# A change to a kernel

A Trainium2 kernel in Tile. Each change is traced through the code before it is run; then its result is given, and at the end why.

## The inputs

From the reference program:

~~~python
D_MODEL = 2048
BATCH = 1
SEQ = 256
DEPTH = 2
N_MIXERS = 2
N_RET_LAYERS = (DEPTH + 1) // 2
N_MLA_LAYERS = DEPTH // 2
RET_QK_DIM = 256
RET_HEADS = D_MODEL // RET_QK_DIM
RET_V_DIM = 2 * RET_QK_DIM
RET_QK = RET_HEADS * RET_QK_DIM
RET_VD = RET_HEADS * RET_V_DIM
RET_IN = 2 * RET_QK + 2 * RET_VD
RET_CHUNK = 128
MLA_NOPE = 128
MLA_ROPE = 64
MLA_V = 128
MLA_HEADS = D_MODEL // MLA_V
MLA_Q_LORA = D_MODEL // 4
MLA_KV_LORA = 512
MLA_IN = MLA_Q_LORA + MLA_KV_LORA + MLA_ROPE
MLA_Q_BLOCK = 128
D_FF = -(-8 * D_MODEL // (3 * 256)) * 256
ROPE_THETA = 10000.0
NORM_EPS = 1e-6
POS_OFFSET_MAX = 4096
kernel_name = "hybrid_retention_mla_swiglu_sandwich"
_drawn_inputs = setup_inputs
def setup_inputs(seed: int = 0) -> dict:
    key = jax.random.key(seed)
    ks = jax.random.split(key, 17)
    f32 = jnp.float32
    def w(k, shape, fan_in):
        return jax.random.normal(k, shape, f32) * (fan_in ** -0.5)
    def gain(k, shape):
        return 1.0 + 0.02 * jax.random.normal(k, shape, f32)
    x = jax.random.normal(ks[0], (BATCH, SEQ, D_MODEL), f32)
    positions = (jnp.arange(SEQ, dtype=jnp.int32)[None, :]
                 + jax.random.randint(ks[1], (BATCH, 1), 0, POS_OFFSET_MAX, dtype=jnp.int32))
    return {
        "x": x,
        "positions": positions,
        "norm_mix_pre": gain(ks[2], (DEPTH, D_MODEL)),
        "norm_mix_post": gain(ks[3], (DEPTH, D_MODEL)),
        "norm_ffn_pre": gain(ks[4], (DEPTH, D_MODEL)),
        "norm_ffn_post": gain(ks[5], (DEPTH, D_MODEL)),
        "ret_w_in": w(ks[6], (N_RET_LAYERS, D_MODEL, RET_IN), D_MODEL),
        "ret_gn_g": gain(ks[7], (N_RET_LAYERS, RET_VD)),
        "ret_w_out": w(ks[8], (N_RET_LAYERS, RET_VD, D_MODEL), RET_VD),
        "mla_w_in": w(ks[9], (N_MLA_LAYERS, D_MODEL, MLA_IN), D_MODEL),
        "mla_g_q": gain(ks[10], (N_MLA_LAYERS, MLA_Q_LORA)),
        "mla_g_kv": gain(ks[11], (N_MLA_LAYERS, MLA_KV_LORA)),
        "mla_w_uq": w(ks[12], (N_MLA_LAYERS, MLA_Q_LORA, MLA_HEADS * (MLA_NOPE + MLA_ROPE)), MLA_Q_LORA),
        "mla_w_ukv": w(ks[13], (N_MLA_LAYERS, MLA_KV_LORA, MLA_HEADS * (MLA_NOPE + MLA_V)), MLA_KV_LORA),
        "mla_w_out": w(ks[14], (N_MLA_LAYERS, MLA_HEADS * MLA_V, D_MODEL), MLA_HEADS * MLA_V),
        "ffn_w_gu": w(ks[15], (DEPTH, D_MODEL, 2 * D_FF), D_MODEL),
        "ffn_w_down": w(ks[16], (DEPTH, D_FF, D_MODEL), D_FF),
    }
def setup_inputs(seed=0):
    import zlib
    import numpy as np
    out = dict(_drawn_inputs(seed))
    spreads = {}
    factors = {'norm_ffn_post': 3.124, 'mla_g_q': 5.276, 'mla_g_kv': 3.812}
    for name, (base, spread) in spreads.items():
        noise = np.random.default_rng([zlib.crc32(name.encode()), seed]).standard_normal(out[name].shape)
        drawn = base * np.exp(spread * noise) if base else spread * noise
        out[name] = __import__('jax').numpy.asarray(drawn.astype(out[name].dtype))
    for name, factor in factors.items():
        out[name] = (out[name] * factor).astype(out[name].dtype)
    return out
~~~

## The kernel

This version passes the check below. Parts that the changes do not touch are left out, as marked.

~~~python
import math
from contextlib import ExitStack
import concourse.bass as bass
import concourse.tile as tile
from concourse import mybir
from concourse._compat import with_exitstack
F32 = mybir.dt.float32
F32R = mybir.dt.float32r
I32 = mybir.dt.int32
AF = mybir.ActivationFunctionType
ALU = mybir.AluOpType
PSUM = bass.MemoryType.PSUM
P = 128
SEQ = 256
D = 2048
DT = D // P
NT = SEQ // P
EPS = 1e-6
RH, RK, RV = 8, 256, 512
FF = 5632
AH, NOPE, ROPE, AV = 16, 128, 64, 128
QD = NOPE + ROPE
LORA = 512
NF_R, NF_M = RK // 2, ROPE // 2
NF = NF_R + NF_M
G_MIX, G_FFN, G_GN, G_Q, G_KV = 0, 32, 64, 96, 100
NG = 104
GU_SEVENS = (3, 4)
DN_SEVENS = (2, 5, 8, 11, 14, 17)
RTO_SEVENS = (2, 6, 10)
QK_SEVENS, VG_SEVENS = 2, 3
C_INV, C_ID, C_MASK, C_TWICE = 0, NF, NF + P, NF + 3 * P
C_DEC = C_TWICE + ROPE
NC = C_DEC + RH * 3 * P
MAGIC = 1.5 * 2.0**23
def _split_two_pi():
    parts, rest = [], 2.0 * math.pi
    for _ in range(3):
        unit = 2.0 ** (math.floor(math.log2(rest)) - 11)
        part = math.floor(rest / unit) * unit
        parts.append(part)
        rest -= part
    return parts
@with_exitstack
def trunk(
    ctx: ExitStack,
    tc: tile.TileContext,
    x: bass.AP,
    pos: bass.AP,
    gains: bass.AP,
    consts: bass.AP,
    g_mix_post: bass.AP,
    g_ffn_post: bass.AP,
    ret_qk: bass.AP,
    ret_vg: bass.AP,
    ret_out: bass.AP,
    mla_c: bass.AP,
    mla_kr: bass.AP,
    mla_up: bass.AP,
    mla_out: bass.AP,
    w_gu: bass.AP,
    w_down: bass.AP,
    out: bass.AP,
):
    nc = tc.nc
    nc.scalar.preload_act_table_set("silu_and_others")
    sb = ctx.enter_context(tc.tile_pool(name="sb", bufs=1))
    ps = ctx.enter_context(tc.tile_pool(name="ps", bufs=1, space=PSUM))
    def mm_bank(name):
        return ps.tile([P, 512], F32, tag="mm", bufs=6, name=name)
    def misc_bank(name):
        return ps.tile([P, 512], F32, tag="misc", bufs=2, name=name)
    junk = sb.tile([P, 512], mybir.dt.bfloat16, tag="junk", name="junk")
# ... lines 74 to 76 left out
    def use(n):
        for _ in range(n):
            nc.tensor.matmul(warm, idle[:, 0:P], idle, start=True, stop=True)
    use(7)
    xs = sb.tile([P, NT, D], F32, tag="xs", name="xs")
    cst = sb.tile([P, C_DEC], F32, tag="cst", name="cst")
    gcol = sb.tile([P, NG], F32, tag="gcol", name="gcol")
    pos_i = sb.tile([P, NT], I32, tag="posi", name="pos_i")
# ... lines 85 to 90 left out
    mhalf = sb.tile([P, 8], F32, tag="mhalf", name="mhalf")
    nc.vector.memset(mhalf, -0.5)
    def small(n, tag, bufs, name):
        return sb.tile([P, n], F32, tag=tag, bufs=bufs, name=name)
    def rsqrt(v, n, tag, bufs, name):
        r = small(n, tag, bufs, name)
        nc.gpsimd.tensor_tensor(out=r, in0=v, in1=mhalf[:, 0:n], op=ALU.pow)
        return r
    def squares(src, acc):
        n = src.shape[-1]
        nc.scalar.activation(out=junk[:, 0:n], in_=src, func=AF.Square, accum_out=acc)
    steps, order = [0], [0]
    todo = []
    def later(k, fn):
        order[0] += 1
        todo.append((steps[0] + k, order[0], fn))
    def step():
        steps[0] += 1
        while True:
            due = sorted(x for x in todo if x[0] < steps[0])
            if not due:
                return
            todo.remove(due[0])
            due[0][2]()
    cos_t = sb.tile([P, NT, NF], F32, tag="cos", name="cos_t")
    sin_t = sb.tile([P, NT, NF], F32, tag="sin", name="sin_t")
    def rotary_tables():
        with tc.tile_pool(name="rot", bufs=1) as rp:
            posf = rp.tile([P, NT], F32, name="posf")
            nc.vector.tensor_copy(out=posf, in_=pos_i)
            ang = rp.tile([P, NT, NF], F32, tag="rot", bufs=7, name="ang")
# ... lines 122 to 125 left out
            def rounded(src, scale, name):
                a = rp.tile([P, NT, NF], F32, tag="rot", bufs=7, name=f"{name}_a")
                nc.vector.tensor_scalar(
                    a, src, scalar1=scale, scalar2=MAGIC, op0=ALU.mult, op1=ALU.add
                )
                b = rp.tile([P, NT, NF], F32, tag="rot", bufs=7, name=f"{name}_b")
                nc.vector.tensor_scalar(b, a, scalar1=-MAGIC, scalar2=None, op0=ALU.add)
                return b
            k = rounded(ang, 1.0 / (2.0 * math.pi), "k")
            kh = rounded(k, 1.0 / 4096.0, "kh")
            kl = rp.tile([P, NT, NF], F32, tag="rot", bufs=7, name="kl")
# ... lines 137 to 140 left out
            for n, part in enumerate(_split_two_pi()):
                for m, (count, factor) in enumerate(((kh, 4096.0), (kl, 1.0))):
                    nxt = rp.tile([P, NT, NF], F32, tag="rot", bufs=7, name=f"r{n}{m}")
# ... lines 144 to 148 left out
            rc = rp.tile([P, NT, NF], F32, tag="rot", bufs=7, name="rc")
            nc.vector.tensor_scalar(rc, r, scalar1=lim, scalar2=-lim, op0=ALU.min, op1=ALU.max)
            ra = rp.tile([P, NT, NF], F32, tag="rot", bufs=7, name="ra")
            nc.vector.scalar_tensor_tensor(
                out=ra, in0=rc, scalar=-1.0, in1=rc, op0=ALU.mult, op1=ALU.max
            )
            rb = rp.tile([P, NT, NF], F32, tag="rot", bufs=7, name="rb")
# ... lines 156 to 160 left out
    tp7 = ctx.enter_context(tc.tile_pool(name="tp7", bufs=1))
    wp = ctx.enter_context(tc.tile_pool(name="wp", bufs=1))
    RAW, WB, MV = 4, 5, 6
    def split(hi, lo, src, g=None):
        if g is None:
            nc.scalar.copy(out=hi, in_=src)
            nc.vector.tensor_sub(out=lo, in0=src, in1=hi.bitcast(F32))
        else:
            nc.scalar.activation(out=hi, in_=src, func=AF.Copy, scale=g)
            nc.vector.scalar_tensor_tensor(
                out=lo, in0=src, scalar=g, in1=hi.bitcast(F32), op0=ALU.mult, op1=ALU.subtract
            )
    def weights(load, parts, name):
        raw = wp.tile([P, 1024], F32, tag="raw", bufs=RAW, name=f"{name}_raw")
        load(raw)
        hi = wp.tile([P, 1024], F32R, tag="whi", bufs=WB, name=f"{name}_hi")
        lo = wp.tile([P, 1024], F32R, tag="wlo", bufs=WB, name=f"{name}_lo")
        for a, n, g in parts:
            split(hi[:, a : a + n], lo[:, a : a + n], raw[:, a : a + n], g)
        return hi, lo, raw
    def gain(col, kt):
        return None if col is None else gcol[:, col + kt : col + kt + 1]
    def left_sums(a00, a01, a10, a11, sums, hi, lo):
        nc.vector.tensor_sub(out=sums[:, 0], in0=a10, in1=a11)
        nc.vector.tensor_sub(out=sums[:, 1], in0=sums[:, 0], in1=a00)
        nc.vector.tensor_sub(out=sums[:, 2], in0=a00, in1=a10)
        nc.vector.tensor_add(out=sums[:, 3], in0=sums[:, 1], in1=a01)
        split(hi, lo, sums)
    def right_sums(raw0, raw1, name):
# ... lines 190 to 192 left out
        ta = tp7.tile([P, 1024], F32, tag="tsum", bufs=2, name=f"{name}_ta")
        tb = tp7.tile([P, 1024], F32, tag="tsum", bufs=2, name=f"{name}_tb")
# ... lines 195 to 199 left out
        for both, src, n in ((ta, (1, 3), "a"), (tb, (2, 4), "b")):
            hi = wp.tile([P, 1024], F32R, tag="whi", bufs=WB, name=f"{name}_t{n}hi")
            lo = wp.tile([P, 1024], F32R, tag="wlo", bufs=WB, name=f"{name}_t{n}lo")
# ... lines 203 to 209 left out
    ):
        cols = [(0, 512), (512, 512)]
        if banks is None:
            banks = [[mm_bank(f"{name}_b{t}{c}") for c in range(2)] for t in range(NT)]
        else:
            cols = banks[1]
            banks = banks[0]
# ... lines 217 to 219 left out
        def product(bank, a, b):
            for i, j in ((0, 0), (0, 1), (1, 0)):
                plan.append(("mm", bank, lambda a=a, i=i: a()[i], lambda b=b, j=j: b()[j]))
        def run(t, kt, cs):
            for i, j in ((0, 0), (0, 1), (1, 0)):
                for c in cs:
                    a, n = cols[c]
                    plan.append((
                        "mm", (t, c), lambda kt=kt, c=c, i=i: lhs(kt, t, c)[i],
                        lambda kt=kt, a=a, n=n, j=j: w[kt][j][:, a : a + n],
                    ))
        def runs(t, some, by_bank):
            if by_bank:
                for c in range(2):
                    for kt in some:
                        run(t, kt, (c,))
                    if t == 1 and c == 0 and between is not None:
                        plan.append(("do", lambda: between(banks)))
            else:
                for kt in some:
                    run(t, kt, (0, 1))
        def load_one(kt):
            step()
            w[kt] = load(kt, True) if kt % 2 == 0 and kt // 2 in sevens else load(kt)
        def sums(p):
            w["t", p] = right_sums(w[2 * p][2], w[2 * p + 1][2], f"{name}_w{p}")
        def m_banks():
            for i, bank in ((1, mm_bank), (6, mm_bank), (5, misc_bank), (7, misc_bank)):
                ms[i] = bank(f"{name}_m{i}")
        def seven(p, final):
            k0, k1 = 2 * p, 2 * p + 1
            def b(kt, c):
                return lambda: tuple(x[:, c * 512 : (c + 1) * 512] for x in w[kt][:2])
# ... lines 253 to 258 left out
            }
            for i in (1, 6, 5, 7, 2, 3, 4) if final else (1, 2, 3, 5, 7, 6, 4):
                product(*m[i])
        parts = {}
        def combine():
            def kept(n):
                return wp.tile([P, 512], F32, tag="mv", bufs=MV, name=f"{name}_mv{n}")
            m1, u, v = kept(0), kept(1), kept(2)
            nc.scalar.copy(out=m1, in_=ms[1])
            nc.vector.tensor_add(out=u, in0=ms[6], in1=m1)
            nc.vector.tensor_add(out=v, in0=ms[7], in1=u)
            nc.vector.tensor_sub(out=u, in0=ms[5], in1=u)
            x = tp7.tile([P, 1024], F32, tag="tsum", bufs=2, name=f"{name}_mx")[:, 0:512]
            nc.vector.tensor_sub(out=x, in0=ms[5], in1=v)
            parts.update({(0, 0): m1, (0, 1): u, (1, 0): v, (1, 1): x})
        def add(t, c):
            src = parts[t, c]
            nc.vector.tensor_tensor(out=banks[t][c], in0=banks[t][c], in1=src, op=ALU.add)
        def adds(t):
            for c in range(2):
                plan.append(("add", (t, c), lambda c=c: add(t, c)))
        sevens = sorted(sevens)
        after = 2 * sevens[-1] + 2 if sevens else kts
        held = [[], []]
        for kt in range(kts):
# ... lines 284 to 304 left out
            pairs = after <= kt < after + 4 and kt % 2 == after % 2
            if last or lead <= kt + 1 < kts - max(skew - 1, 0) and not pairs:
                runs(1, held[1], last and skew > 1)
                held[1] = []
        carry_out(plan, banks, cols, ms)
        return banks
    def carry_out(plan, banks, cols, ms):
        begun, added = set(), {}
        ends = {}
        for n, e in enumerate(plan):
            if e[0] == "add":
                added[e[1]] = added.get(e[1], 0) + 1
            elif e[0] == "mm":
                ends[e[1], added.get(e[1], 0)] = n
        added = {}
        for n, e in enumerate(plan):
            if e[0] == "do":
                e[1]()
            elif e[0] == "add":
                e[2]()
                added[e[1]] = added.get(e[1], 0) + 1
            else:
                bank = e[1]
                out = banks[bank[0]][bank[1]][:, 0 : cols[bank[1]][1]] if isinstance(bank, tuple) else ms[bank]
                nc.tensor.matmul(
                    out, e[2](), e[3](), start=bank not in begun,
# ... lines 331 to 333 left out
    def first_sevens(lhs, kts, w, g, name, n, left):
# ... lines 335 to 337 left out
        plan = []
        raw1, t2, wt, last = {}, {}, {}, {}
        def mm(bank, a, b):
            for i, j in ((0, 0), (0, 1), (1, 0)):
                plan.append(("mm", bank, lambda i=i: a()[i], lambda j=j: b()[j]))
        def parts(nm):
            hi = wp.tile([P, 1024], F32R, tag="whi", bufs=WB, name=f"{name}_{nm}hi")
            lo = wp.tile([P, 1024], F32R, tag="wlo", bufs=WB, name=f"{name}_{nm}lo")
            return hi, lo
        def half(x, i):
            return tuple(y[:, i * 512 : (i + 1) * 512] for y in x)
        def begin(p):
            step()
            raw = wp.tile([P, 1024], F32, tag="raw", bufs=RAW, name=f"{name}_s0")
            nc.sync.dma_start(out=raw, in_=w[g, 2 * p])
            step()
            raw1[p] = r1 = sb.tile([P, 1024], F32, tag="y4", bufs=4, name=f"{name}_s1")
            nc.sync.dma_start(out=r1, in_=w[g, 2 * p + 1])
            b00, b01, b11 = raw[:, 0:512], raw[:, 512:1024], r1[:, 512:1024]
            ta = tp7.tile([P, 1024], F32, tag="tsum", bufs=2, name=f"{name}_ta")
            t2[p] = wp.tile([P, 512], F32, tag="mv", bufs=MV, name=f"{name}_t2")
            b, a = parts("b"), parts("a")
            nc.vector.tensor_add(out=ta[:, 0:512], in0=b00, in1=b01)
            nc.vector.tensor_add(out=t2[p], in0=ta[:, 0:512], in1=b11)
            split(*half(b, 0), b00)
            split(*half(b, 1), t2[p])
            nc.vector.tensor_add(out=ta[:, 512:1024], in0=b01, in1=b11)
            split(*a, ta)
            wt["b", p], wt["a", p] = b, a
        def rest(p):
            wt["c", p] = parts("c")
            split(*wt["c", p], raw1[p])
        def fourth(p):
            if p % 2 == 0:
                last[0] = parts("d")
            nc.vector.tensor_add(out=t2[p], in0=t2[p], in1=raw1[p][:, 0:512])
            wt["d", p] = half(last[0], p % 2)
            split(*wt["d", p], t2[p])
        kept = {}
        def copy_first():
            kept["m1"] = wp.tile([P, 512], F32, tag="mv", bufs=MV, name=f"{name}_mv0")
            nc.scalar.copy(out=kept["m1"], in_=banks[0][0])
        def sum_u():
            kept["u"] = wp.tile([P, 512], F32, tag="mv", bufs=MV, name=f"{name}_mv1")
            nc.vector.tensor_add(out=kept["u"], in0=banks[0][1], in1=kept["m1"])
        def sum_v():
            nc.vector.tensor_tensor(out=banks[1][0], in0=banks[1][0], in1=kept["u"], op=ALU.add)
            nc.scalar.copy(out=kept["m1"], in_=banks[1][0])
        def sum_c01():
            nc.vector.tensor_tensor(out=banks[0][1], in0=banks[1][1], in1=kept["u"], op=ALU.subtract)
        def sum_c11():
            nc.vector.tensor_tensor(out=banks[1][1], in0=banks[1][1], in1=kept["m1"], op=ALU.subtract)
        def s(p, i):
            return lambda: tuple(x[:, i] for x in left(p))
        for p in range(n):
            k0, k1 = 2 * p, 2 * p + 1
            plan.append(("do", lambda p=p: begin(p)))
            mm((0, 0), lambda k0=k0: lhs(k0, 0, 0), lambda p=p: half(wt["b", p], 0))
            if p == n - 1:
                plan.append(("add", (0, 0), copy_first))
            mm((0, 1), s(p, 1), lambda p=p: half(wt["b", p], 1))
            if p == n - 1:
                plan.append(("do", sum_u))
            mm((1, 0), s(p, 2), lambda p=p: half(wt["a", p], 1))
            if p == n - 1:
                plan.append(("add", (1, 0), sum_v))
            mm((1, 1), s(p, 0), lambda p=p: half(wt["a", p], 0))
        plan.append(("add", (0, 1), sum_c01))
        plan.append(("add", (1, 1), sum_c11))
        for p in range(n):
            plan.append(("do", lambda p=p: rest(p)))
            mm((0, 0), lambda p=p: lhs(2 * p + 1, 0, 0), lambda p=p: half(wt["c", p], 0))
        for p in range(n):
            mm((0, 1), s(p, 3), lambda p=p: half(wt["c", p], 1))
        for p in range(n):
            plan.append(("do", lambda p=p: fourth(p)))
            mm((1, 0), lambda p=p: lhs(2 * p + 1, 1, 0), lambda p=p: wt["d", p])
        tiles = {}
        def one(kt):
            step()
            tiles[kt] = load(kt)
        for kt in range(2 * n, kts):
            plan.append(("do", lambda kt=kt: one(kt)))
            for t in range(NT):
                for i, j in ((0, 0), (0, 1), (1, 0)):
                    for c in range(2):
                        plan.append((
                            "mm", (t, c), lambda kt=kt, t=t, c=c, i=i: lhs(kt, t, c)[i],
                            lambda kt=kt, c=c, j=j: tiles[kt][j][:, c * 512 : (c + 1) * 512],
                        ))
        carry_out(plan, banks, cols, {})
        return banks
    def tile_load(w, g, name, halves=0):
        def load(kt, first_half=False):
            n = 512 if kt < halves or first_half else 1024
            def dma(raw):
                for a in range(0, 1024, 512 if kt < halves else 1024):
                    m = 512 if kt < halves else 1024
                    nc.sync.dma_start(out=raw[:, a : a + m], in_=w[g, kt, :, a : a + m])
            parts = [(a, n, None) for a in range(0, 512 if first_half else 1024, n)]
            return weights(dma, parts, f"{name}_w{kt}")
        return load
    hp = ctx.enter_context(tc.tile_pool(name="hp", bufs=1))
    hT = hp.tile([P, DT, 2, NT, P], F32R, tag="hT", name="hT")
    PIECES = ((0, 2), (2, 2), (4, 4), (8, 4), (12, 4))
    watch = [None]
    def watched(pairs):
        made, held, tiles = {}, {}, [None]
        def seen(t, k0, n, part):
            for p in range(pairs):
                if k0 <= 2 * p < k0 + n:
                    held[t, p] = part[:, 2 * p - k0], part[:, 2 * p - k0 + 1]
                    if (1 - t, p) in held:
                        f, hi, lo = tiles[0](len(made))
                        left_sums(*held[0, p], *held[1, p], f, hi, lo)
                        made[p] = hi, lo
        watch[0] = seen
        return made, tiles
    def norm_piece(t, i, ssq, col):
        k0, n = PIECES[i]
        tp = misc_bank(f"htp{t}{i}")
        for j in range(n):
            nc.tensor.transpose(
                tp[:, j * P : (j + 1) * P], xs[:, t, (k0 + j) * P : (k0 + j + 1) * P], ident
            )
        ks = slice(k0, k0 + n)
        part = wp.tile([P, 512], F32, tag="mv", bufs=MV, name=f"hx{t}{i}")
        part = part[:, 0 : n * P].rearrange("p (j q) -> p j q", j=n)
        nc.vector.tensor_tensor(
            out=part, in0=tp[:, 0 : n * P].rearrange("p (j q) -> p j q", j=n),
            in1=gcol[:, col + k0 : col + k0 + n][:, :, None].to_broadcast([P, n, P]), op=ALU.mult,
        )
        split(hT[:, ks, 0, t, :], hT[:, ks, 1, t, :], part)
        if watch[0] is not None:
            watch[0](t, k0, n, part)
        later(1, lambda: squares(xs[:, t, k0 * P : (k0 + n) * P], ssq[:, i : i + 1]))
    def rms(ssq, n, tag, name):
        s = small(1, "s1", 4, f"{name}_s")
        nc.vector.tensor_reduce(out=s, in_=ssq, axis=mybir.AxisListType.X, op=ALU.add)
        v = small(1, "v1", 4, f"{name}_v")
        nc.vector.tensor_scalar(v, s, scalar1=1.0 / n, scalar2=EPS, op0=ALU.mult, op1=ALU.add)
        return rsqrt(v, 1, tag, 4, f"{name}_r")
    def h_lhs(kt, t, c):
        return hT[:, kt, 0, t, :], hT[:, kt, 1, t, :]
    rx_next = [None] * NT
    gu_next = [None]
    NEXT = ((1, 0, 2), (3, 1, 0), (3, 1, 1), (4, 1, 2), (5, 0, 3), (6, 1, 3), (8, 0, 4), (9, 1, 4))
    def next_input(make, ssq, name, col):
        def piece(t, i):
            make(t, i)
            norm_piece(t, i, ssq[t], col)
            if i == len(PIECES) - 1:
                later(2, lambda: rx_next.__setitem__(t, rms(ssq[t], D, "rx", f"{name}{t}")))
        return piece
    def closing(act, kts, w, g_post, col, name, gain_tile, skew=4, sevens=(), sums=None):
# ... lines 493 to 497 left out
        def parted(half, b):
            ah = wp.tile([P, 2, NT, P], F32R, tag="ah", bufs=3, name=f"{name}_ah")
            al = wp.tile([P, 2, NT, P], F32R, tag="al", bufs=3, name=f"{name}_al")
            a = act(2 * b, 2)
            split(ah, al, a)
            parts[half, b] = ah, al
            if b in sevens:
                f, hi, lo = sums()
                left_sums(a[:, 0, 0], a[:, 1, 0], a[:, 0, 1], a[:, 1, 1], f, hi, lo)
                parts["s", half, b] = hi, lo
        def update(t, k0, n):
            sl = slice(k0 * P, (k0 + n) * P)
            nc.vector.scalar_tensor_tensor(
                out=xs[:, t, sl], in0=yg[t, k0 // 8][:, k0 % 8 * P : (k0 % 8 + n) * P], scalar=r[t], in1=xs[:, t, sl],
                op0=ALU.mult, op1=ALU.add,
            )
        def finish(t):
            for c in range(4):
                sl = slice(c * 512, (c + 1) * 512)
                update(t, 4 * c, 4)
                nc.sync.dma_start(out=ov[:, t, sl], in_=xs[:, t, sl])
        if not last:
            nxt = [small(len(PIECES), "nxt", 4, f"{name}_nx{t}") for t in range(NT)]
            piece = next_input(lambda t, i: update(t, *PIECES[i]), nxt, f"{name}_x", col)
        parted(0, 0)
        for half in range(2):
            def lhs(kt, t, c):
                ah, al = parts[half, kt // 2]
                return ah[:, kt % 2, t, :], al[:, kt % 2, t, :]
            slices = tile_load(w, half, f"{name}{half}")
            def load(kt, *first_half):
                if kt == 8:
                    gp[0] = gain_tile(f"{name}_gp")
                    nc.sync.dma_start(
                        out=gp[0], in_=g_post[half * 1024 : (half + 1) * 1024].partition_broadcast(P)
                    )
                if kt % 2 == 0:
                    if kt + 2 < kts:
                        parted(half, kt // 2 + 1)
                    elif half == 0:
                        parted(1, 0)
                return slices(kt, *first_half)
            def stats(banks, t):
                for c in range(2):
                    col = half * 2 + c
                    squares(banks[t][c], ssq[t][:, col : col + 1])
                    if col == 2:
# ... lines 545 to 558 left out
            def scaled(banks, t):
                yg[t, half] = y = sb.tile([P, 1024], F32, tag="y4", bufs=4, name=f"{name}_y{t}")
                for c in range(2):
                    sl = slice(c * 512, (c + 1) * 512)
                    nc.vector.tensor_tensor(out=y[:, sl], in0=banks[t][c], in1=gp[0][:, sl], op=ALU.mult)
            def first_done(banks):
                stats(banks, 0)
                if last:
                    scaled(banks, 0)
                    finish(0)
                else:
                    piece(0, 0)
                    piece(0, 1)
                    scaled(banks, 0)
            banks = group(
                lhs, kts, load, f"{name}{half}", skew=skew if half else 0, tail=2 if half else 0,
                between=first_done if half else None, sevens=sevens,
                left=lambda p, half=half: parts["s", half, p],
            )
            if half:
                stats(banks, 1)
                scaled(banks, 1)
            else:
                for t in range(NT):
                    stats(banks, t)
                    scaled(banks, t)
        if last:
            finish(1)
        else:
            for k, t, i in NEXT:
                later(k, lambda t=t, i=i: piece(t, i))
    def retention():
        first = [small(len(PIECES), "nxt", 4, f"first{t}") for t in range(NT)]
        def load_x(c, t):
            nc.sync.dma_start(
                out=xs[:, t, c * 512 : (c + 1) * 512], in_=xv[:, t, c * 512 : (c + 1) * 512]
            )
        def load_constants():
            nc.sync.dma_start(out=pos_i, in_=pos)
            nc.sync.dma_start(out=cst[:, 0:C_ID], in_=consts[:, 0:C_ID])
            nc.sync.dma_start(out=cst[:, C_MASK:C_DEC], in_=consts[:, C_MASK:C_DEC])
        def tiles(n):
            f = wp.tile([P, 4, P], F32, tag="mv", bufs=MV, name="rxf")
            hi = wp.tile([P, 4, P], F32R, tag="ah", bufs=3, name="rxh")
            lo = wp.tile([P, 4, P], F32R, tag="al", bufs=3, name="rxl")
            return f, hi, lo
        ins, where = watched(max(QK_SEVENS, VG_SEVENS))
        where[0] = tiles
        load_x(0, 0)
        later(0, lambda: norm_piece(0, 0, first[0], G_MIX))
        later(0, lambda: norm_piece(0, 1, first[0], G_MIX))
        later(0, lambda: use(3))
        nc.sync.dma_start(out=gcol, in_=gains)
        for k, c, t in ((1, 0, 1), (2, 1, 0), (3, 1, 1), (5, 2, 0), (6, 2, 1), (8, 3, 0), (9, 3, 1)):
            later(k, lambda c=c, t=t: load_x(c, t))
        later(10, load_constants)
        for k, t, i in (
            (2, 1, 0), (2, 1, 1), (3, 0, 2), (3, 1, 2),
            (7, 0, 3), (7, 1, 3), (10, 0, 4), (10, 1, 4),
        ):
            later(k, lambda t=t, i=i: norm_piece(t, i, first[t], G_MIX))
        def qk_group(gq):
            name = f"rqk{gq}"
            if gq:
                return first_sevens(h_lhs, DT, ret_qk, gq, name, QK_SEVENS, lambda p: ins[p])
            return group(h_lhs, DT, tile_load(ret_qk, gq, name, 1), name, lead=3)
        def vg_group(h):
            return first_sevens(h_lhs, DT, ret_vg, h, f"rvg{h}", VG_SEVENS, lambda p: ins[p])
        with tc.tile_pool(name="rt_s", bufs=1) as sp:
            scores = {}
            def rotated(banks, rope_c, rope_s, rp):
                res = []
                for t in range(NT):
                    bc = rope_c[:, t, :][:, None, None, :].to_broadcast([P, 2, 2, NF_R])
                    bs = rope_s[:, t, :][:, None, None, :].to_broadcast([P, 2, 2, NF_R])
                    ab = []
                    for c in range(2):
                        v = banks[t][c].rearrange("p (h two f) -> p h two f", h=2, two=2)
                        a = rp.tile([P, 2, 2, NF_R], F32, tag="ra", bufs=2, name="rope_a")
                        b = rp.tile([P, 2, 2, NF_R], F32, tag="rb", bufs=2, name="rope_b")
                        nc.vector.tensor_tensor(out=a, in0=v, in1=bc, op=ALU.mult)
                        nc.vector.tensor_tensor(out=b, in0=v, in1=bs, op=ALU.mult)
                        ab.append((a, b))
                    for a, b in ab:
                        o = rp.tile([P, 2, 2, NF_R], F32, tag="ro", bufs=4, name="rope_o")
                        nc.vector.tensor_sub(out=o[:, :, 0, :], in0=a[:, :, 0, :], in1=b[:, :, 1, :])
                        nc.vector.tensor_add(out=o[:, :, 1, :], in0=b[:, :, 0, :], in1=a[:, :, 1, :])
                        res.append(o.rearrange("p h two f -> p (h two) f"))
                return res
            def head_scores(gq, rot, rp):
                dec = rp.tile([P, 2, 3 * P], F32, tag="dec", bufs=1, name=f"dec{gq}")
                nc.sync.dma_start(
                    out=dec,
                    in_=consts[:, C_DEC + gq * 6 * P : C_DEC + (gq + 1) * 6 * P].rearrange(
                        "p (h c) -> p h c", h=2
                    ),
                )
                qkT = rp.tile([P, 2, 4, NT, P], F32, tag="qkT", bufs=1, name=f"qkT{gq}")
                def transposes(t, c):
                    tp = misc_bank(f"rtp{gq}{t}{c}")
                    for j in range(4):
                        nc.tensor.transpose(tp[:, j * P : (j + 1) * P], rot[2 * t + c][:, j, :], ident)
                    nc.scalar.copy(
                        out=qkT[:, c, :, t, :], in_=tp.rearrange("p (j q) -> p j q", j=4)
                    )
                def products(h2):
# ... lines 665 to 672 left out
                    pr = sp.tile([P, 3 * P], F32, tag="pr", bufs=RH, name=f"pr{gq}{h2}")
# ... lines 674 to 682 left out
            with tc.tile_pool(name="rt_q", bufs=1) as rp:
                rope_c = rp.tile([P, NT, NF_R], F32, name="rope_c")
                rope_s = rp.tile([P, NT, NF_R], F32, name="rope_s")
# ... lines 686 to 698 left out
            with tc.tile_pool(name="rt_v", bufs=1) as rp:
                yT = rp.tile([P, RH * 4, NT, P], F32, name="yT")
                def mixed(h, t, pr, v, sg):
# ... lines 702 to 707 left out
                    for n, (left, right) in enumerate(terms):
                        nc.tensor.matmul(y, left, right, start=n == 0, stop=n == len(terms) - 1)
                    st = rp.tile([P, 6], F32, tag="bst", bufs=4, name="bst")
                    nc.vector.bn_stats(out=st, in_=y)
                    mv = rp.tile([P, 2], F32, tag="bmv", bufs=4, name="bmv")
                    nc.vector.bn_aggr(out=mv, in_=st)
                    ve = rp.tile([P, 1], F32, tag="bve", bufs=4, name="bve")
                    nc.vector.tensor_scalar(ve, mv[:, 1:2], scalar1=EPS, scalar2=None, op0=ALU.add)
                    rs = rsqrt(ve, 1, "grs", 4, "grs")
                    z = rp.tile([P, RV], F32, tag="z", bufs=2, name="z")
# ... lines 718 to 722 left out
                    def transposes():
                        tp = misc_bank(f"ztp{h}{t}")
                        for j in range(4):
                            nc.tensor.transpose(
                                tp[:, j * P : (j + 1) * P], z[:, j * P : (j + 1) * P], ident
                            )
                        for j in range(4):
                            nc.scalar.activation(
                                out=yT[:, h * 4 + j, t, :], in_=tp[:, j * P : (j + 1) * P], func=AF.Copy,
                                scale=gain(G_GN, h * 4 + j),
                            )
                    later(10, transposes)
                for h in range(RH):
                    if h:
                        banks = vg_group(h)
                    vh = rp.tile([P, NT, RV], F32R, tag="vh", bufs=1, name=f"vh{h}")
                    vl = rp.tile([P, NT, RV], F32R, tag="vl", bufs=1, name=f"vl{h}")
                    ph = rp.tile([P, 3 * P], F32R, tag="ph", bufs=1, name=f"ph{h}")
                    pl = rp.tile([P, 3 * P], F32R, tag="pl", bufs=1, name=f"pl{h}")
                    split(ph, pl, scores[h])
                    sg = rp.tile([P, NT, RV], F32, tag="sg", bufs=1, name=f"sg{h}")
                    for t in range(NT):
                        split(vh[:, t, :], vl[:, t, :], banks[t][0], rx[t])
                        nc.scalar.activation(
                            out=sg[:, t, :], in_=banks[t][1], func=AF.Silu, scale=rx[t]
                        )
                    for t in range(NT):
                        later(2 + t, lambda h=h, t=t, pr=(ph, pl), v=(vh, vl), sg=sg: mixed(h, t, pr, v, sg))
                def sums():
                    both = ("vh", "vl")[sums.n % 2]
                    sums.n += 1
                    s = rp.tile([P, 2, 4, P], F32R, tag=both, bufs=1, name="rs")
                    f = wp.tile([P, 4, P], F32, tag="mv", bufs=MV, name="rsf")
                    return f, s[:, 0], s[:, 1]
                sums.n = 0
                gu_next[0] = watched(max(GU_SEVENS))
                closing(
                    lambda k0, n: yT[:, k0 : k0 + n], RH * 4, ret_out, g_mix_post[0], G_FFN, "rto",
                    lambda name: rp.tile([P, 1024], F32, tag="sg", bufs=1, name=name), sevens=RTO_SEVENS, sums=sums,
                )
    def swiglu(i):
        with tc.tile_pool(name=f"ff{i}", bufs=1) as fp:
            aT = fp.tile([P, FF // P, NT, P], F32, name=f"aT{i}")
            def transposes(j, t, a):
                tp = misc_bank(f"ftp{i}{j}{t}")
                for b in range(4):
                    nc.tensor.transpose(tp[:, b * P : (b + 1) * P], a[:, b * P : (b + 1) * P], ident)
                nc.scalar.copy(
                    out=aT[:, j * 4 : j * 4 + 4, t, :], in_=tp.rearrange("p (j q) -> p j q", j=4)
                )
            def sums(n=0):
                f = wp.tile([P, 4, P], F32, tag="mv", bufs=MV, name=f"sf{i}")
                if n < 2:
                    hi = fp.tile([P, 4, P], F32R, tag="sa", bufs=4, name=f"sh{i}")
                    lo = fp.tile([P, 4, P], F32R, tag="sa", bufs=4, name=f"sl{i}")
                else:
                    hi = wp.tile([P, 4, P], F32R, tag="ah", bufs=3, name=f"sh{i}")
                    lo = wp.tile([P, 4, P], F32R, tag="al", bufs=3, name=f"sl{i}")
                return f, hi, lo
            ins, where = gu_next[0]
            where[0] = sums
            for j in range(FF // 512):
                name = f"gu{i}_{j}"
                if j:
                    banks = first_sevens(
                        h_lhs, DT, w_gu[i], j, name, GU_SEVENS[j % len(GU_SEVENS)], lambda p: ins[p]
                    )
                else:
                    banks = group(h_lhs, DT, tile_load(w_gu[i], j, name), name, lead=4)
                watch[0] = None
                both = fp.tile([P, NT, 512], F32, tag="fa", bufs=1, name="fa")
                for t in range(NT):
                    sg = fp.tile([P, 512], F32, tag="fsg", bufs=2, name="fsg")
                    nc.scalar.activation(out=sg, in_=banks[t][0], func=AF.Silu, scale=rx_next[t])
                    a = both[:, t, :]
                    nc.vector.scalar_tensor_tensor(
                        out=a, in0=banks[t][1], scalar=rx_next[t], in1=sg, op0=ALU.mult, op1=ALU.mult
                    )
                    later(2 + t, lambda j=j, t=t, a=a: transposes(j, t, a))
            closing(
                lambda k0, n: aT[:, k0 : k0 + n], FF // P, w_down[i], g_ffn_post[i],
                None if i else G_MIX + DT, f"dn{i}",
                lambda name: fp.tile([P, 1024], F32, tag="fa", bufs=1, name=name), sevens=DN_SEVENS, sums=sums,
            )
    def mla():
        with tc.tile_pool(name="ml", bufs=1) as mp:
            oT = mp.tile([P, AH, NT, P], F32, name="oT")
            c_hi = mp.tile([P, 8, NT, P], F32R, name="c_hi")
            c_lo = mp.tile([P, 8, NT, P], F32R, name="c_lo")
            krT = mp.tile([P, 2, NT, P], F32, name="krT")
            nc.vector.memset(krT, 0.0)
            scale = {}
            def rotate(pool, src, c, s, n, dst, name):
                bc = c[:, None, None, :].to_broadcast([P, n, 2, NF_M])
                bs = s[:, None, None, :].to_broadcast([P, n, 2, NF_M])
                a = pool.tile([P, n, 2, NF_M], F32, tag="ra", bufs=2, name=f"{name}a")
                b = pool.tile([P, n, 2, NF_M], F32, tag="rb", bufs=2, name=f"{name}b")
                nc.vector.tensor_tensor(out=a, in0=src, in1=bc, op=ALU.mult)
                nc.vector.tensor_tensor(out=b, in0=src, in1=bs, op=ALU.mult)
                nc.vector.tensor_sub(out=dst[:, :, 0, :], in0=a[:, :, 0, :], in1=b[:, :, 1, :])
                nc.vector.tensor_add(out=dst[:, :, 1, :], in0=b[:, :, 0, :], in1=a[:, :, 1, :])
            with tc.tile_pool(name="ml_c", bufs=1) as cp:
                kr_raw = cp.tile([P, DT, ROPE], F32, name="kr_raw")
                kr_w = cp.tile([P, DT, 2, ROPE], F32R, name="kr_w")
                krp = cp.tile([P, 2, NT, P], F32, name="krp")
                def kr_weights():
                    nc.sync.dma_start(out=kr_raw, in_=mla_kr)
                    for kt in range(DT):
                        split(
                            kr_w[:, kt, 0, :], kr_w[:, kt, 1, :], kr_raw[:, kt, :]
                        )
                later(10, kr_weights)
                cs = {}
                def kept(banks, t):
                    for c in range(2):
                        cv = cp.tile([P, LORA], F32, tag="cv", bufs=4, name=f"cv{t}{c}")
                        if c:
                            nc.vector.tensor_copy(out=cv, in_=banks[t][c])
                        else:
                            nc.scalar.copy(out=cv, in_=banks[t][c])
                        cs[t, c] = cv
                def latents(t, c):
                    tp = misc_bank(f"ctp{t}{c}")
                    for j in range(4):
                        nc.tensor.transpose(
                            tp[:, j * P : (j + 1) * P], cs[t, c][:, j * P : (j + 1) * P], ident
                        )
                    k4 = slice(4 * c, 4 * c + 4)
                    split(c_hi[:, k4, t, :], c_lo[:, k4, t, :], tp.rearrange("p (j q) -> p j q", j=4))
                def first_done(banks):
                    kept(banks, 0)
                    for c in range(2):
                        latents(0, c)
                banks = group(
                    h_lhs, DT, tile_load(mla_c, 0, "mc"), "mc", lead=4, skew=4, tail=2,
                    between=first_done,
                )
                kept(banks, 1)
                kr_bank = mm_bank("kr")
                for kt in range(DT):
                    nc.tensor.matmul(
                        kr_bank, kr_w[:, kt].rearrange("p a c -> p (a c)"),
                        hT[:, kt].rearrange("p a t q -> p (a t q)"), start=kt == 0, stop=kt == DT - 1,
                    )
                nc.scalar.copy(out=krp, in_=kr_bank.rearrange("p (a t q) -> p a t q", a=2, t=NT))
                for c in range(2):
                    later(2, lambda c=c: latents(1, c))
                for t in range(NT):
                    rx = rx_next[t]
                    sq = mp.tile([P, 2], F32, tag="csq", bufs=2, name=f"csq{t}")
                    for c in range(2):
                        squares(cs[t, c], sq[:, c : c + 1])
                    r2 = mp.tile([P, 1], F32, tag="r2", bufs=2, name="r2")
# ... lines 876 to 878 left out
                    v = mp.tile([P, 2], F32, tag="cvar", bufs=2, name="cvar")
                    nc.vector.tensor_scalar(v, sq, scalar1=r2, scalar2=EPS, op0=ALU.mult, op1=ALU.add)
                    rr = rsqrt(v, 2, "crs", 2, f"crs{t}")
                    s = mp.tile([P, 2], F32, tag="cscl", bufs=2, name=f"cscl{t}")
                    nc.vector.tensor_scalar(s, rr, scalar1=rx, scalar2=None, op0=ALU.mult)
                    sqs = mp.tile([P, 1], F32, tag="cqs", bufs=2, name=f"cqs{t}")
# ... lines 885 to 888 left out
                    for what, r in (("k", rx), ("q", sqs)):
                        for nm, src in (("c", cos_t), ("s", sin_t)):
                            tb = mp.tile([P, NF_M], F32, name=f"tab{what}{nm}{t}")
# ... lines 892 to 896 left out
                def rotary_key():
                    tp = misc_bank("krtp")
                    for t in range(NT):
# ... lines 900 to 904 left out
                        kr2 = cp.tile([P, 2, 2, NF_M], F32, tag="kr2", bufs=2, name=f"kr2{t}")
# ... lines 906 to 920 left out
                def pair_products(hp):
                    name = f"uq{hp}"
                    def load(kt):
                        def dma(raw):
                            nc.sync.dma_start(out=raw[:, 0 : 2 * QD + 512], in_=mla_up[hp, kt])
                        return weights(
                            dma, [(0, 2 * QD, gain(G_Q, kt)), (2 * QD, 512, gain(G_KV, kt))], f"{name}_w{kt}"
                        )
                    def lhs(kt, t, c):
                        return c_hi[:, c * 4 + kt, t, :], c_lo[:, c * 4 + kt, t, :]
                    qb = [[mm_bank(f"q{hp}{t}{c}") for c in range(2)] for t in range(NT)]
                    return group(
                        lhs, 4, load, name, lead=2 if hp else 4, banks=(qb, [(0, 2 * QD), (2 * QD, 512)])
                    )
                qb = pair_products(0)
            with tc.tile_pool(name="ml_a", bufs=1) as ap:
                def attention(hp, qb):
                    qkT = ap.tile([P, 4, NT, P], F32, tag="aqkT", bufs=1, name=f"aqkT{hp}")
                    qrT = ap.tile([P, NT, P], F32, tag="aqrT", bufs=1, name=f"aqrT{hp}")
                    kvs, qns = [], []
                    qr = ap.tile([P, NT, 2, 2, NF_M], F32, tag="qr", bufs=2, name="qr")
                    for t in range(NT):
                        sqs, skv, tabs = scale[t]
                        q4 = qb[t][0][:, 0 : 2 * QD].rearrange("p (h c) -> p h c", h=2)
                        qn = ap.tile([P, 2, NOPE], F32, tag="qn", bufs=2, name="qn")
# ... lines 946 to 950 left out
                        kv = ap.tile([P, 2, NOPE + AV], F32, tag=f"kv{t}", bufs=2, name=f"kv{t}")
# ... lines 952 to 956 left out
                    def transposes(t):
                        tp = misc_bank(f"atp{hp}{t}")
                        for h in range(2):
                            nc.tensor.transpose(tp[:, h * P : (h + 1) * P], qns[t][:, h, :], ident)
                        for h in range(2):
                            nc.tensor.transpose(
                                tp[:, (2 + h) * P : (3 + h) * P], kvs[t][:, h, 0:NOPE], ident
                            )
                        nc.vector.tensor_copy(
                            out=qkT[:, :, t, :], in_=tp.rearrange("p (j q) -> p j q", j=4)
                        )
                    def rotary():
                        tp = misc_bank(f"artp{hp}")
                        for t in range(NT):
                            nc.tensor.transpose(
                                tp[:, t * P : (t + 1) * P],
                                qr[:, t].rearrange("p h two f -> p (h two f)"), ident,
                            )
                        nc.scalar.copy(out=qrT, in_=tp[:, 0 : 2 * P].rearrange("p (t q) -> p t q", t=NT))
                    ps_ = {}
                    def scores(h):
# ... lines 978 to 989 left out
                        mx = ap.tile([P, 2], F32, tag="mx", bufs=4, name="mx")
                        sums = ap.tile([P, 2], F32, tag="sums", bufs=4, name="sums")
                        e = ap.tile([P, 3 * P], F32, tag="ex", bufs=2, name="ex")
                        for t, sl in ((1, slice(0, 2 * P)), (0, slice(2 * P, 3 * P))):
                            nc.vector.tensor_reduce(
                                out=mx[:, t : t + 1], in_=sc[:, sl], axis=mybir.AxisListType.X,
                                op=ALU.max, negate=True,
                            )
                            nc.scalar.activation(
# ... lines 999 to 1001 left out
                        ri = ap.tile([P, 2], F32, tag="ri", bufs=4, name="ri")
# ... lines 1003 to 1008 left out
                    def mixed(h):
# ... lines 1010 to 1012 left out
                                tp[:, b * P : (b + 1) * P], ps_[h][:, a * P : (a + 1) * P], ident
                            )
                        pT = ap.tile([P, 3 * P], F32, tag="pT", bufs=2, name="pT")
                        nc.vector.tensor_copy(out=pT, in_=tp[:, 0 : 3 * P])
                        def values():
                            o = misc_bank(f"ao{hp}{h}")
                            nc.tensor.matmul(
                                o[:, 0 : 2 * P], kvs[0][:, h, NOPE:], pT[:, 0 : 2 * P], start=True, stop=False
                            )
                            nc.tensor.matmul(
                                o[:, P : 2 * P], kvs[1][:, h, NOPE:], pT[:, 2 * P : 3 * P], start=False, stop=True
                            )
                            nc.scalar.copy(
                                out=oT[:, hp * 2 + h, :, :],
                                in_=o[:, 0 : 2 * P].rearrange("p (t q) -> p t q", t=2),
                            )
                        later(1, values)
                    later(1, lambda: transposes(0))
                    later(1, lambda: transposes(1))
                    later(1, rotary)
                    for h in range(2):
                        later(2 + h, lambda h=h: scores(h))
                        later(4 + h, lambda h=h: mixed(h))
                for hp in range(AH // 2):
                    if hp:
                        qb = pair_products(hp)
                    attention(hp, qb)
                gu_next[0] = watched(max(GU_SEVENS))
                closing(
                    lambda k0, n: oT[:, k0 : k0 + n], AH, mla_out, g_mix_post[1], G_FFN + DT, "mlo",
                    lambda name: ap.tile([P, 1024], F32, tag="aqkT", bufs=1, name=name),
                )
    retention()
    swiglu(0)
    mla()
    swiglu(1)
def _constants():
    import numpy as np
    inv = np.concatenate(
        [
            (10000.0 ** (-np.arange(0, d, 2, dtype=np.float64) / d)).astype(np.float32)
            for d in (RK, ROPE)
        ]
    )
    c = np.zeros((P, NC), np.float32)
    c[:, C_INV : C_INV + NF] = inv
    c[:, C_ID : C_ID + P] = np.eye(P)
    c[:, C_TWICE : C_TWICE + ROPE] = np.tile(np.eye(ROPE), (2, 1))
    i = np.arange(P)
    diag = np.where(i[None, :] <= i[:, None], 0.0, -1e30)
    c[:, C_MASK : C_MASK + P] = diag
    c[:, C_MASK + P : C_MASK + 2 * P] = diag
    rel = i[None, :] - i[:, None]
    for h in range(RH):
        lg = float(np.log1p(-np.exp2(np.float32(-5.0 - h))))
        inner = np.where(rel >= 0, np.exp(lg * np.maximum(rel, 0)), 0.0)
        across = np.exp(lg * (rel + P))
        c[:, C_DEC + h * 3 * P : C_DEC + (h + 1) * 3 * P] = (
# ... lines 1071 to 1073 left out
def kernel(**inputs):
# ... lines 1075 to 1087 left out
    def sliced(w, n):
        k = w.shape[0] // P
        return np.ascontiguousarray(w.reshape(k, P, -1, n).transpose(2, 0, 1, 3))
    def paired(w):
        k = w.shape[0] // P
        w = w.reshape(k, P, 2, -1, 512).transpose(3, 0, 1, 2, 4)
        return np.ascontiguousarray(w).reshape(-1, k, P, 1024)
    arrays = {
# ... lines 1096 to 1101 left out
        "ret_qk": paired(a["ret_w_in"][0][:, : 2 * D]),
        "ret_vg": paired(a["ret_w_in"][0][:, 2 * D :]),
        "ret_out": sliced(a["ret_w_out"][0], 1024),
        "mla_c": sliced(a["mla_w_in"][0][:, : 2 * LORA], 1024),
        "mla_kr": np.ascontiguousarray(
            a["mla_w_in"][0][:, 2 * LORA :].reshape(DT, P, ROPE).transpose(1, 0, 2)
        ),
        "mla_up": np.concatenate(
            [sliced(a["mla_w_uq"][0], 2 * QD), sliced(a["mla_w_ukv"][0], 512)], axis=-1
        ),
        "mla_out": sliced(a["mla_w_out"][0], 1024),
        "w_gu": np.stack([paired(w) for w in a["ffn_w_gu"]]),
        "w_down": np.stack([sliced(w, 1024) for w in a["ffn_w_down"]]),
    }
# ... lines 1116 to 1118 left out
    args = [
        nc.dram_tensor(n, v.shape, mybir.dt.from_np(v.dtype), kind="ExternalInput").ap()
        for n, v in arrays.items()
    ]
    o = nc.dram_tensor("out", (SEQ, D), F32, kind="ExternalOutput").ap()
# ... lines 1124 to 1128 left out
~~~

## The check

Each version is built for the chip and then run in the instruction-level simulator with its race detector on. The run must end, and the outputs must be finite and agree with the reference within bounds. A version can fail by a data race, a semaphore race, a deadlock, NaN or inf, wrong values, a read of memory that it has not written, or a refusal by the build. The simulator fills memory that was never written with NaN and refuses most reads of bytes that still belong to an earlier tile. Tile gives a tile its slot at its first write; tiles of one tag take their slots in the order in which the code first writes them, while other ready work may be reordered; a deadlock over slots is found when the kernel is built.

## Change 1, to the kernel above

~~~diff
--- before.py
+++ after.py
@@ -25,10 +25,10 @@
 NF = NF_R + NF_M
 G_MIX, G_FFN, G_GN, G_Q, G_KV = 0, 32, 64, 96, 100
 NG = 104
-GU_SEVENS = (3, 4)
+GU_SEVENS = 4
 DN_SEVENS = (2, 5, 8, 11, 14, 17)
 RTO_SEVENS = (2, 6, 10)
-QK_SEVENS, VG_SEVENS = 2, 3
+QK_SEVENS, VG_SEVENS = 3, 3
 C_INV, C_ID, C_MASK, C_TWICE = 0, NF, NF + P, NF + 3 * P
 C_DEC = C_TWICE + ROPE
 NC = C_DEC + RH * 3 * P
@@ -401,7 +401,9 @@
             mm((1, 0), s(p, 2), lambda p=p: half(wt["a", p], 1))
             if p == n - 1:
                 plan.append(("add", (1, 0), sum_v))
-            mm((1, 1), s(p, 0), lambda p=p: half(wt["a", p], 0))
+            for q in (range(p - 1, p + 1) if p == n - 1 else range(p - 1, p)):
+                if q >= 0:
+                    mm((1, 1), s(q, 0), lambda q=q: half(wt["a", q], 0))
         plan.append(("add", (0, 1), sum_c01))
         plan.append(("add", (1, 1), sum_c11))
         for p in range(n):
@@ -755,7 +757,7 @@
                     f = wp.tile([P, 4, P], F32, tag="mv", bufs=MV, name="rsf")
                     return f, s[:, 0], s[:, 1]
                 sums.n = 0
-                gu_next[0] = watched(max(GU_SEVENS))
+                gu_next[0] = watched(GU_SEVENS)
                 closing(
                     lambda k0, n: yT[:, k0 : k0 + n], RH * 4, ret_out, g_mix_post[0], G_FFN, "rto",
                     lambda name: rp.tile([P, 1024], F32, tag="sg", bufs=1, name=name), sevens=RTO_SEVENS, sums=sums,
@@ -785,7 +787,7 @@
                 name = f"gu{i}_{j}"
                 if j:
                     banks = first_sevens(
-                        h_lhs, DT, w_gu[i], j, name, GU_SEVENS[j % len(GU_SEVENS)], lambda p: ins[p]
+                        h_lhs, DT, w_gu[i], j, name, GU_SEVENS, lambda p: ins[p]
                     )
                 else:
                     banks = group(h_lhs, DT, tile_load(w_gu[i], j, name), name, lead=4)
@@ -1037,7 +1039,7 @@
                     if hp:
                         qb = pair_products(hp)
                     attention(hp, qb)
-                gu_next[0] = watched(max(GU_SEVENS))
+                gu_next[0] = watched(GU_SEVENS)
                 closing(
                     lambda k0, n: oT[:, k0 : k0 + n], AH, mla_out, g_mix_post[1], G_FFN + DT, "mlo",
                     lambda name: ap.tile([P, 1024], F32, tag="aqkT", bufs=1, name=name),
~~~

### Trace

1. The diff, hunk by hunk.
   - Constants: `GU_SEVENS` goes from `(3, 4)` to the integer 4, and `QK_SEVENS` from 2 to 3. These set `n` in `first_sevens`, so they touch tags `whi`/`wlo` (5), `mv` (6), `y4` (4), `raw` (4), `tsum` (2) and the tiles in `ins`.
   - `first_sevens`: the product into bank (1, 1) from `wt["a", p]` is issued one trip later, and the last trip issues two.
   - Retention closing: `watched(GU_SEVENS)` replaces `watched(max(GU_SEVENS))`.
   - `swiglu`: every `j >= 1` passes 4, where even `j` passed 3.
   - `mla` closing: the same `watched` edit.

2. Names first. The printed uses of `GU_SEVENS` were two `max(...)` calls and one subscript with `len`; all three are rewritten for an integer. `QK_SEVENS` stays an integer in `max(QK_SEVENS, VG_SEVENS)`, which is 3 as before. No printed use still treats the integer as a tuple.

3. Loop indices of `for q in (range(p - 1, p + 1) if p == n - 1 else range(p - 1, p))`.
   - For n = 4: p=0 gives q=-1, skipped; p=1 gives 0; p=2 gives 1; p=3 gives 2 and 3.
   - For n = 3: p=0 none; p=1 gives 0; p=2 gives 1 and 2.
   - Each pair is multiplied once, in the old order within the bank. `lambda q=q` binds the value, and `s(q, 0)` captures its own argument, so late evaluation in `carry_out` finds the right `q`.

4. Is `wt["a", q]` still in its slot when it is read a trip late? With n = 4, `whi` tiles are written in the order b0 a0 b1 a1 b2 a2 b3 a3, c0..c3, d, d', numbered 0 to 13, over five slots.
   - a2 (5) comes five after b0, read in trip 0. b3 (6) comes five after a0, whose late product is emitted at the end of trip 1, before `begin(3)`. a3 (7) comes five after b1, read in trip 1.
   - c0 (8) comes five after a1, read at the end of trip 2. c1 comes five after b2. c2 (10) comes five after a2, and c3 five after b3; both are read in trip 3, before any `rest`.
   - d (12) comes five after a3. d' (13) comes five after c0, whose (0, 0) and (0, 1) products are both emitted before `fourth(2)`.
   
   At most a(p-1), b(p) and a(p) are live in the first phase, and four c plus one d later, so five slots hold. `wlo` follows the same sequence.

5. The same count for n = 3, now used by `ret_qk`: b0 a0 b1 a1 b2 a2 c0 c1 c2 d d', numbered 0 to 10. c0 comes five after a0, c1 after b1, c2 after a1 (read at the end of trip 2), d after b2, and d' after a2. Every old reader precedes the new writer, so no slot cycle arises here.

6. Do the other tags carry the larger `n`?
   - `mv`: with n = 4, t2[0..3] live until `fourth`, plus `m1` and `u`, is exactly 6. In the QK groups it is 3 + 2 = 5. Could a `norm_piece` or a `rxf` tile need a seventh meanwhile? The pieces are queued at no more than 10 steps, and the preceding plain `group` takes 16 steps, so they finish before any `first_sevens`.
   - `y4`: four `raw1` tiles fill four slots. `yg` tiles from a closing are last read by updates queued up to step 9, inside the j = 0 group. The closing after j = 10 writes its own `y` after `fourth(3)` has read `raw1[3]`.
   - `raw`: one per pair, read inside `begin`. `tsum`: `ta` is also read there.
   
   None of these holds a tile past its replacement.

7. Does `ins[p]` exist for the added indices? QK reads `ins[0..2]`. Pair 2 needs k = 4 and 5, in PIECES entry (4, 4), made for both t at `later(3)` in QK group 0; `watched` already covered three pairs. For gate/up, `watched(4)` makes pairs 0 to 3. Pair 3 needs k = 6 and 7 from the same (4, 4) entry, queued at steps 3 and 4 of j = 0, before j = 1. The `watch[0] = None` comes after that group. All bytes are written under those names.

8. Lifetime of `ins[2]` and `ins[3]` in `swiglu`: they take two of three `ah`/`al` slots, and pairs 0 and 1 take four `sa`. At j = 10 the reader is now n = 4, so `ins[3]` is read one group later than before. The closing's first `ah` write, `parted(0, 0)`, is emitted after that group returns, and the `sa` writes likewise. This closes.

9. Bank (1, 1): its first matmul moves from trip 0 to trip 1, behind `begin(1)`, whose two `step()` calls are the group's third and fourth and run callbacks queued at `later(2)` and `later(3)`. In the vg groups after the first those are `mixed`, whose bank line is left out, as are the bank lines of `products`. Suppose `y` comes from tag `mm`: could that block? The six slots would serve (0,0), (0,1), (1,0), two `y`, then (1,1). The old group's four banks were read by `split` and Silu before this group. Each `bn_stats` reads `y` in its own callback; the lines forming `z` are unseen. In that case six new tiles fit the six slots of `mm`. No cycle follows from the printed lines.

10. Accumulation: `start=bank not in begun` sets the flag on q = 0's first product, wherever it stands. The Trainium skill says such a matmul clears the has-written bits of its whole 2 KiB bank; `[P, 512]` fp32 owns that bank alone. The bits stay set through VectorE rewrites, so matmuls after `sum_c11` add to its result. The stop flag lines are left out, but the last (1, 1) product before the add remains the last one in `plan`.

11. Combination order: `sum_c01` reads `banks[1][1]` and `sum_c11` rewrites it, both appended after the whole loop, so after q = n-1. `sum_u` and `sum_v` read (0, 1), (1, 0), `m1` and `u`, none of which depend on (1, 1). Each of the two reads one PSUM input, the other being the SBUF tile `u` or `m1`, so VectorE's single PSUM input is respected. Tile inserts the PE to DVE waits on the bank.

12. Values: one more pair in QK and in even gate/up slices uses the seven-product form, `kts` loads start at 2n (6 or 8) and cover the rest up to 16, and no pair is skipped or doubled. Rounding grows slightly; hi/lo splits stay, and odd slices already ran n = 4. The bounds themselves are not printed, leaving small doubt.

13. Weighing: no fault was met. The riskiest access is the late read of `wt["a", p-1]` after `begin(p)` has written two more tiles; it closes because b(p+2) and later tiles are first written only after the product emitted at the end of trip p. Remaining doubt lies in rounding and in unseen bank use by callbacks. A pass is expected.

Verdict before the run: it passes the check (chance of passing: 88 in 100).

### Result

The version passed the check. It also gave the right result on a Trainium2 chip.

## Why change 1 passed

A near version deadlocked:

~~~text
DeadlockException: Deadlock detected!
Tile rxh_246 (needed by I-252, InstTensorCopy from kernel.py::166) is waiting for a slot of tag 'ah' of pool 'wp' (bufs=3); all of that tag's slots are held by rxh_161, rxh_177, rxh_237.
Tile ph2_3038 (needed by I-3040, InstTensorCopy from kernel.py::166) is waiting for a slot of tag 'ph' of pool 'rt_v' (bufs=1); all of that tag's slots are held by ph1_2637.
Tile rvg1_w12_raw_2545 (needed by I-2546, InstDMACopy from kernel.py::438) is waiting for a slot of tag 'raw' of pool 'wp' (bufs=4); all of that tag's slots are held by rvg1_w10_raw_2509, rvg1_w11_raw_2527, rvg1_w8_raw_2473, rvg1_w9_raw_2491.
[cut]
~~~

From that version to this one:

~~~diff
--- before.py
+++ after.py
@@ -29,5 +29,5 @@
 DN_SEVENS = (2, 5, 8, 11, 14, 17)
 RTO_SEVENS = (2, 6, 10)
-QK_SEVENS, VG_SEVENS = 3, (3, 4)
+QK_SEVENS, VG_SEVENS = 3, 3
 C_INV, C_ID, C_MASK, C_TWICE = 0, NF, NF + P, NF + 3 * P
 C_DEC = C_TWICE + ROPE
@@ -605,5 +605,5 @@
             lo = wp.tile([P, 4, P], F32R, tag="al", bufs=3, name="rxl")
             return f, hi, lo
-        ins, where = watched(max(QK_SEVENS, *VG_SEVENS))
+        ins, where = watched(max(QK_SEVENS, VG_SEVENS))
         where[0] = tiles
         load_x(0, 0)
@@ -626,5 +626,5 @@
             return group(h_lhs, DT, tile_load(ret_qk, gq, name, 1), name, lead=3)
         def vg_group(h):
-            return first_sevens(h_lhs, DT, ret_vg, h, f"rvg{h}", VG_SEVENS[h % 2], lambda p: ins[p])
+            return first_sevens(h_lhs, DT, ret_vg, h, f"rvg{h}", VG_SEVENS, lambda p: ins[p])
         with tc.tile_pool(name="rt_s", bufs=1) as sp:
             scores = {}
@@ -788,5 +788,5 @@
                 if j:
                     banks = first_sevens(
-                        h_lhs, DT, w_gu[i], j, name, GU_SEVENS, lambda p: ins[p],
+                        h_lhs, DT, w_gu[i], j, name, GU_SEVENS, lambda p: ins[p]
                     )
                 else:
~~~

The change raises `QK_SEVENS`, which feeds `watched(max(QK_SEVENS, VG_SEVENS))`. Each retention pair takes one `ah` and one `al` tile in `tiles`, both `bufs=3`. With `QK_SEVENS, VG_SEVENS = 3, 3` the maximum stays 3: three pairs fill three slots.

The near version's `(3, 4)` made that maximum 4. Its message names the fourth, `rxh_246`, waiting on `ah` while `rxh_161`, `rxh_177` and `rxh_237` hold all three. Those holders are read by every `vg_group` up to the last head, and `rvg1`, run with n = 4 (its loads start at `w8`), needs the fourth pair. So the slots cannot free first. The `ph2` and `raw` waits are likely downstream. The message shows the wait and its holders; that a slot frees only after its tile's last reader is Tile's rule, and the counts come from the code. That build gave no program, so nothing reached a chip.

Gate/up can use four pairs because its `sums` puts pairs 0 and 1 in `sa` (`bufs=4`) and only pairs 2 and 3 in `ah`/`al`.

The delayed `wt["a", q]` product also holds: that tile has sequence index 2q+1, and index 2q+6, five later, is first written after trip q+1, or after trip q for the last pair. With n = 4, `mv` needs four `t2`, `m1` and `u`: exactly six.

The trace in hindsight. The verdict rested mainly on steps 4 to 6, whose slot counts recount correctly, and on step 2's "which is 3 as before".

Step 7 is false in "queued at steps 3 and 4": `NEXT` has `(1, 0, 2)` and `(4, 1, 2)`, so steps 1 and 4. Its conclusion stands.

Step 8 counted `ah`/`al` only for `swiglu`. No step set retention's three pairs against `bufs=3`, the limit the near version broke.

Step 9 rested on left-out bank lines. The pass settles that no slot cycle arises there, and that step 12's rounding stays inside the bounds.

To carry over. When a change raises a count that sets how many long-lived tiles are made, count the tiles the maker then takes from each tag, add the other tiles of that tag that are live with them, and compare the sum with that tag's `bufs`, for every maker, up to the last group that reads them.
